# A change to a kernel

A Trainium2 kernel in raw Bass. Each change is traced through the code before it is run; then its result is given, and at the end why.

## The inputs

From the reference program:

~~~python
D_MODEL = 1024
BATCH = 1
SEQ = 512
DEPTH = 1
CHUNK = 64
EPS = 1e-6
SSM_WIDTH = 512
SSM_GROUP = 16
SSM_GROUPS = SSM_WIDTH // SSM_GROUP
SSM_STATE = 64
DT_MIN = 1e-3
DT_MAX = 1e-1
ATT_HEADS = 8
HEAD_DIM = 128
ATT_WIDTH = ATT_HEADS * HEAD_DIM
Q_BLOCK = 128
N_BRANCHES = 2
IN_SPLITS = (
    SSM_WIDTH,
    SSM_WIDTH + ATT_WIDTH,
    SSM_WIDTH + 2 * ATT_WIDTH,
    SSM_WIDTH + 3 * ATT_WIDTH,
    SSM_WIDTH + 3 * ATT_WIDTH + ATT_HEADS,
    SSM_WIDTH + 3 * ATT_WIDTH + ATT_HEADS + D_MODEL,
)
IN_COLS = SSM_WIDTH + 3 * ATT_WIDTH + ATT_HEADS + N_BRANCHES * D_MODEL
PEER_HEADS = 8
PEER_KEYS = 128
PEER_EXPERTS = PEER_KEYS * PEER_KEYS
PEER_QUERY = 256
PEER_HALF = PEER_QUERY // 2
PEER_TOPK = 16
TOKEN_BLOCK = 128
DEPTH_2 = 2
ROPE_THETA = 10000.0
NORM_EPS = 1e-6
A_HEADS = 8
A_NOPE = 64
A_ROPE = 32
A_KV_RANK = 128
A_V_DIM = 64
A_SCALE = (A_NOPE + A_ROPE) ** -0.5
IDX_HEADS = 8
IDX_DIM = 64
TOPK_MAX = 256
B_HEADS = 4
B_QK_DIM = 64
C_HEADS = 16
def setup_inputs(seed=0):
    out = dict(first_inputs(seed))
    for name, value in second_inputs(seed + 1).items():
        if name != "x":
            out[name + "_2"] = value
    return out
def setup_inputs(seed=0):
    import zlib
    import numpy as np
    out = dict(_drawn_inputs(seed))
    spreads = {}
    factors = {'mix_norm_g': 4.815,
     'ssm_a_re': 64.0,
     'ssm_a_im': 3.64,
     'ssm_log_step': 3.778,
     'ssm_b_re': 4.8,
     'ssm_b_im': 4.864,
     'ssm_c_re': 4.852,
     'ssm_c_im': 4.911,
     'q_norm_g': 8.0,
     'k_norm_g': 8.0,
     'ffn_norm_g': 6.378,
     'norm_mix_2': 4.899,
     'norm_ffn_2': 5.333,
     'norm_final_2': 8.112,
     'ev_kv_gain_2': 8.0,
     'ev_lambda_2': 4.304,
     'ev_subln_2': 22.32,
     'od_cmp_pe_2': 12.622}
    for name, (base, spread) in spreads.items():
        noise = np.random.default_rng([zlib.crc32(name.encode()), seed]).standard_normal(out[name].shape)
        drawn = base * np.exp(spread * noise) if base else spread * noise
        out[name] = __import__('jax').numpy.asarray(drawn.astype(out[name].dtype))
    for name, factor in factors.items():
        out[name] = (out[name] * factor).astype(out[name].dtype)
    return out
~~~

## The kernel

This version passes the check below. Parts that the changes do not touch are left out, as marked.

~~~python
import math
from collections import namedtuple
from contextlib import ExitStack, nullcontext
import numpy as np
import concourse.bass as bass
from concourse import mybir
F32 = mybir.dt.float32
BF16 = mybir.dt.bfloat16
F32R = mybir.dt.float32r
U32 = mybir.dt.uint32
ALU = mybir.AluOpType
ACT = mybir.ActivationFunctionType
AX = mybir.AxisListType
P = 128
T = 512
TT = T // P
# ... lines 17 to 21 left out
SSM_W, SSM_H, SSM_G, SSM_S = 512, 16, 32, 64
PAIRS = SSM_G // 2
SSM_T = SSM_W // P
FOX_H = 8
PEER_H, PEER_K, TOPK = 8, 128, 16
SLOTS = PEER_H * TOPK
DSA_H, DSA_SEL = 8, T // 4
DIFF_H = 4
# ... lines 30 to 40 left out
        self.sem = sem
# ... lines 42 to 50 left out
    def __init__(self, eng, tally, turn=None, per=0, tick=None):
        self.eng, self.tally, self.turn, self.per, self.tick = eng, tally, turn, per, tick
# ... lines 53 to 83 left out
    for _ in range(n):
# ... lines 85 to 91 left out
        self.nc, self.ctx, self.ins = nc, ctx, ins
# ... lines 93 to 100 left out
        self.causal = self.sbuf(ctx, "causal", [P, P])
        self.mask_ident = self.sbuf(ctx, "mask_ident", [P, P], BF16)
        self.mask_causal = self.sbuf(ctx, "mask_causal", [P, P], BF16)
        self.ps = ctx.enter_context(nc.psum_tensor("ps", [P, 8, T], F32))
# ... lines 105 to 110 left out
        self.dve_step = Tally(self.sem("dve_step"))
        self.dve_tick, self.pool_tick, self.sp_tick, self.act_tick = self.sem("dve_tick"), self.sem("pool_tick"), self.sem("sp_tick"), self.sem("act_tick")
    def sbuf(self, ctx, name, shape, dt=F32, at_line=False):
        self.names += 1
        gap = -self.used % LINE if at_line else 0
        if gap:
            ctx.enter_context(self.nc.sbuf_tensor(f"gap_{self.names}", [P, gap // 4], F32))
        size = math.prod(shape[1:]) * (2 if dt == BF16 else 4)
        self.used += gap + -(-size // 32) * 32
        return ctx.enter_context(self.nc.sbuf_tensor(f"{name}_{self.names}", shape, dt))
    def halves(self, ctx, name, shape):
        return Halves(ctx.sbuf(f"{name}_high", shape, at_line=True), ctx.sbuf(f"{name}_low", shape, at_line=True))
    def sem(self, name):
        self.names += 1
        return self.nc.alloc_semaphore(f"{name}_{self.names}")
    def stage(self):
        return Stage(self)
class Stage:
    def __init__(self, core):
        self.core, self.used = core, core.used
# ... lines 131 to 134 left out
    def __exit__(self, *failed):
        if not any(failed) and self.sems:
            self.core.nc.clear_and_free_semaphores(self.sems)
            self.core.nc.all_engine_barrier(sem_only=True)
        self.memory.close()
        self.core.used = self.used
    def sbuf(self, name, shape, dt=F32, at_line=False):
        return self.core.sbuf(self.memory, name, shape, dt, at_line)
    def sem(self, name):
        self.sems.append(self.core.sem(name))
        return self.sems[-1]
class Norm:
    def __init__(self, c, ctx, gain, dest, rstd=None, squares=None):
        self.c, self.gain, self.dest = c, gain, dest
# ... lines 149 to 153 left out
        self.gain_in, self.squared, self.summed, self.inverted, self.rooted, self.normed, self.high, self.low = (
            ctx.sem(n) for n in ("gain_in", "squared", "summed", "inverted", "rooted", "normed", "x_high", "x_low"))
# ... lines 156 to 194 left out
    def __init__(self, c, ctx, gain, tiles, plain=None):
# ... lines 196 to 198 left out
        self.gains_in, self.cleared, self.squared, self.high, self.low, self.summed = (
            ctx.sem(n) for n in ("next_gains_in", "cleared", "squared", "x_high", "x_low", "summed"))
# ... lines 201 to 239 left out
    def __init__(self, c, ctx, wide=True, rows=False):
        self.c, self.wide, self.rows = c, wide, rows
        self.summed, self.rooted, self.inverted = (ctx.sem(n) for n in ("rstd_summed", "rstd_rooted", "rstd_inverted"))
# ... lines 243 to 270 left out
    def __init__(self, turns, per_turn, source, kt=KD, parts=1, can_split=2):
        self.turns, self.per_turn, self.source, self.parts = turns, per_turn, source, parts
# ... lines 273 to 299 left out
class SplitAhead:
# ... lines 301 to 303 left out
        self.made = 0
# ... lines 305 to 310 left out
    def high(self, act):
        high, _, whole = self.w.flat(self.c, self.made)
        act.wait_ge(*self.w.first_in(self.c, self.made))
# ... lines 314 to 320 left out
Programs = namedtuple("Programs", "sync gpsimd tensor scalar vector slots_free")
def project(c, w, evacuate, rhs=None, ahead=None, whole=None, before={}, after={}, norm=None, between={}, unrolled=(), alternate=False):
# ... lines 323 to 326 left out
            def _(sp):
                one.sync(sp)
            @block.gpsimd
            def _(pool):
                one.gpsimd(pool)
            @block.tensor
            def _(pe):
                one.tensor(pe)
            @block.scalar
            def _(act):
                one.scalar(act)
            @block.vector
            def _(dve):
                one.vector(dve)
def project_both(c, first, second):
    with c.nc.Block() as block:
        @block.sync
        def _(sp):
            first.sync(sp)
            second.sync(sp)
        @block.gpsimd
        def _(pool):
            first.gpsimd(pool)
            second.gpsimd(pool)
        @block.tensor
        def _(pe):
            first.tensor(pe)
            second.tensor(pe)
        @block.scalar
        def _(act):
            first.scalar(act)
            second.scalar(act)
        @block.vector
        def _(dve):
            first.vector(dve)
            second.vector(dve)
def projection(c, ctx, w, evacuate, rhs=None, ahead=None, whole=None, before={}, after={}, norm=None, between={}, unrolled=(), alternate=False,
               behind=None, wait_x=None, first_bank=0):
    nc = c.nc
    rhs = c.h if rhs is None else rhs
    rhs = rhs if isinstance(rhs, list) else [rhs] * w.per_turn
    turns, per_turn, parts = w.turns, w.per_turn, w.parts
    mm_done, bank_free, high, low = (ctx.sem(n) for n in ("mm_done", "bank_free", "high", "low"))
    x_high, x_low = ctx.sem("x_high"), ctx.sem("x_low")
    if per_turn > 2 and behind is None:
        c.more_halves = c.halves(ctx, "w", [P, per_turn - 2, max(w.kt) * P])
    fresh = w.count(c)
    if ahead is not None:
        ahead.count(c)
    lag = 1 if per_turn > 2 else 0
    split_ahead = SplitAhead(c, ahead, per_turn - lag)
# ... lines 378 to 381 left out
    def turn_loop(eng, body, first=0, last=turns):
# ... lines 383 to 422 left out
        def body(i, first=0):
# ... lines 424 to 435 left out
    def tensor(pe):
# ... lines 437 to 443 left out
        def body(i):
            for b in range(per_turn):
                part, bank = b % parts, first_bank + b // parts + (per_turn // parts * (i % 2) if alternate else 0)
# ... lines 447 to 562 left out
def columns(w, turns, per_turn, col0=0):
# ... lines 564 to 568 left out
def tile_of(buf, i, per_turn, b):
    return buf[:, i * per_turn + b, :]
def project_copy(c, w, dest, ahead=None, before={}, after={}, norm=None, between={}):
    nc = c.nc
    def act(eng, i, wait_tile, bank_free, split):
        for b in range(w.per_turn):
            wait_tile(b)
            nc.scalar.activation(tile_of(dest, i, w.per_turn, b), c.ps[:, b, :], ACT.Copy).then_inc(bank_free, 1)
            split(b)
    project(c, w, {"act": act}, ahead=ahead, before=before, after=after, norm=norm, between=between)
def project_scaled(c, w, dest, ahead=None, before={}):
    nc = c.nc
    assert w.turns == 1
    with c.stage() as ctx:
        copied, scaled = ctx.sem("copied"), ctx.sem("scaled")
        def act(eng, i, wait_tile, bank_free, split):
            for b in range(w.per_turn):
                wait_tile(b)
                nc.scalar.activation(dest[:, b, :], c.ps[:, b, :], ACT.Copy).then_inc(copied, 1)
                eng.wait_ge(copied, b + 1)
                eng.sem_inc(bank_free, 1)
                split(b)
        def scale(pool):
# ... lines 592 to 596 left out
def project_add(c, w, dest, rhs, whole=None, ahead=None, before={}, next_gain=None, plain=None, first=None, ctx=None, ready=None, first_bank=0):
# ... lines 598 to 600 left out
    unrolled = ("dve",) if alternate else ()
    with c.stage() if ctx is None else nullcontext(ctx) as ctx:
        feed = None if next_gain is None else Feed(c, ctx, next_gain, tiles, plain)
        def dve(eng, i, wait_tile, bank_free):
            for b in range(tiles):
                wait_tile(b)
                d = tile_of(dest, i, tiles, b)
                nc.vector.tensor_tensor(d, d, c.ps[:, first_bank + b + (tiles * (i % 2) if alternate else 0), :], ALU.add).then_inc(bank_free, w.parts)
                if feed is not None:
                    feed.dve_tile(eng, i, b)
        def act(eng, i, wait_tile, bank_free, split):
            for b in range(tiles):
                for part in range(w.parts):
                    split(b * w.parts + part)
                hold(eng, bank_free, i * w.per_turn + (w.per_turn + (b + 1) * w.parts), c.act_tick)
                feed.act_tile(eng, i, b)
        if feed is None:
            how = dict(evacuate={"dve": dve}, before=before)
        else:
            how = dict(evacuate={"act": act, "dve": dve}, before={**before, "sp": feed.load, "dve": feed.clear}, after={"dve": feed.end})
        how.update(rhs=rhs, ahead=ahead, whole=whole, unrolled=unrolled if alternate or first is None else "all", alternate=alternate)
        if first is None:
            project(c, w, **how)
        else:
            project_both(c, first, projection(c, ctx, w, behind=first, wait_x=ready, first_bank=first_bank, **how))
def project_swiglu(c, ctx, w, dest, ahead):
# ... lines 627 to 629 left out
    scaled, gated, rescaled, made, dest_high, dest_low = (ctx.sem(n) for n in ("scaled", "gated", "rescaled", "made", "dest_high", "dest_low"))
    def act(eng, i, wait_tile, bank_free, split):
        for j in range(2):
            eng.wait_ge(scaled, i * 2 + (j + 1))
            nc.scalar.activation(gate[:, j, :], gate[:, j, :], ACT.Silu).then_inc(gated, 1)
            split(2 * j)
            eng.wait_ge(made, i * 2 + (j + 1))
            high_half(nc, tile_of(dest.high, i, 2, j), gate[:, j, :]).then_inc(dest_high, 1)
            split(2 * j + 1)
    def dve(eng, i, wait_tile, bank_free):
        v = nc.vector
        for j in range(2):
            wait_tile(2 * j)
            eng.wait_ge(dest_low, i * 2 + (j + 1))
            v.tensor_tensor(gate[:, j, :], c.rstd[:, :], c.ps[:, 2 * j, :], ALU.mult).then_inc(scaled, 1)
# ... lines 645 to 649 left out
            v.tensor_tensor(gate[:, j, :], gate[:, j, :], c.ps[:, 2 * j + 1, :], ALU.mult).then_inc(made, 1)
            eng.wait_ge(made, i * 2 + (j + 1))
            eng.sem_inc(bank_free, 1)
            eng.wait_ge(dest_high, i * 2 + (j + 1))
            low_half(v, tile_of(dest.low, i, 2, j), gate[:, j, :], tile_of(dest.high, i, 2, j)).then_inc(dest_low, 1)
    def invert(dve):
        dve.sem_inc(dest_low, 2)
        late.invert(dve)
        late.wait(dve)
    def ready(pe, b, x):
# ... lines 660 to 671 stand in the diff
        def act(eng, i, wait_tile, bank_free, split):
            for b in range(per_turn):
                wait_tile(b)
                if turned(i, b):
                    nc.scalar.activation(raw[:, b, :], c.ps[:, b, :], ACT.Copy).then_inc(copied, 1)
                split(b)
        def pe(eng, i, b, bank_free):
            if not turned(i, b):
                return
            eng.wait_ge(copied, i * per_turn + (b + 1))
            nc.tensor.matmul(c.ps[:, 4 + b, :], table(i, b)[0][:, :], raw[:, b, :], start=True, stop=True).then_inc(swapped, 1)
        def dve(eng, i, wait_tile, bank_free):
            for b in range(per_turn):
                if not turned(i, b):
                    wait_tile(b)
                    nc.vector.tensor_tensor(dest(i, b), c.ps[:, b, :], c.rstd[:, :], ALU.mult).then_inc(bank_free, 1)
                    continue
# ... lines 689 to 700 stand in the diff
    def __init__(self, w, outputs, buffers=None, first=ROWS_N):
        self.split, self.split_at, self.can_split = 0, 0, 1
        self.view = w.rearrange("(k p) n -> p k n", p=P)
        pieces = []
# ... lines 705 to 714 left out
        for col, n, dest, func in pieces:
# ... lines 716 to 726 left out
        return sum(n for _, _, n, _, _ in self.chunks[j])
# ... lines 728 to 757 left out
def project_rows(c, w, beside={}, ahead=None, late=None, added=None):
# ... lines 759 to 764 left out
    ctx = c.stage()
# ... lines 766 to 772 left out
    with nc.Block() as block:
# ... lines 774 to 789 left out
        def _(pool):
            if w.begun is not None:
                w.begun.low(pool)
            if w.split:
                pool.wait_ge(c.early_low.sem, w.split_at)
                pool.sem_inc(low, w.split)
            for j in range(w.split, n_chunks):
                pool.wait_ge(high, j + 1)
                if added is not None and j == w.split:
                    pool.wait_ge(added.added_up, added.n_sums)
                low_half(nc.gpsimd, w_low[j], whole(j), w_high[j]).then_inc(low, 1)
            split_ahead.low(pool)
# ... lines 802 to 822 left out
        def _(act):
# ... lines 824 to 844 left out
            for j in range(n_chunks):
                for t in range(TT):
                    act.wait_ge(mm_done, TT * j + t + 1)
                    for x, (at, _, n, (name, to), func) in enumerate(w.chunks[j][:w.used[j]]):
                        dest, found = w.buffers[name][:, t, to:to + n], c.ps[:, t, at:at + n]
# ... lines 850 to 863 left out
        def _(dve):
            if added is not None:
                added.dve(dve)
            if late is not None:
                late.invert(dve)
            if "dve" in beside:
                beside["dve"](dve)
    ctx.__exit__()
def ffn_weights(w_gate, w_up, w_down):
    gate, up, down = (w.rearrange("(k p) n -> p k n", p=P) for w in (w_gate, w_up, w_down))
# ... lines 874 to 876 left out
    def part(i, b):
# ... lines 878 to 880 left out
def ffn(c, weights, next_gain, ahead=None, plain=None):
# ... lines 882 to 884 left out
        first, ready = project_swiglu(c, ctx, w_gate_up, a, w_down)
        project_add(c, w_down, c.xT, a, ahead=ahead, next_gain=next_gain, plain=plain, first=first, ctx=ctx, ready=ready, first_bank=4)
# ... lines 887 to 896 left out
            def _(pe):
                late.sum(pe)
                for t in range(TT):
                    for h in range(2):
                        if t == TT - 1:
                            pe.wait_ge(copied[h], 1)
                        for k in range(4):
                            tr = nc.tensor.transpose(c.ps[:, bank(t, h), k * P:(k + 1) * P], gained[:, 4 * h + k, t * P:(t + 1) * P], c.ident[:, :])
                        tr.then_inc(transposed, 1)
            @block.scalar
            def _(act):
                late.root(act)
                late.wait(act)
                for t in range(TT):
                    act.wait_ge(transposed, 2 * t + 1)
                    nc.scalar.activation(rows[:, t, 0:T], c.ps[:, bank(t, 0), :], ACT.Identity, scale=c.rstd_rows[:, t:t + 1]).then_inc(copied[0], 1)
            @block.vector
            def _(dve):
                late.invert(dve)
                late.wait(dve)
                for t in range(TT):
                    dve.wait_ge(transposed, 2 * t + 2)
                    nc.vector.tensor_scalar(rows[:, t, T:D], c.ps[:, bank(t, 1), :], c.rstd_rows[:, t:t + 1], None, ALU.mult).then_inc(copied[1], 1)
            @block.sync
            def _(sp):
                for t in range(TT):
                    for h in range(2):
                        sp.wait_ge(copied[h], t + 1)
                    sp.dma_start(out_rows[:, t, :], rows[:, t, :]).then_inc(stored, 16)
                sp.wait_ge(stored, 16 * TT)
def attention(c, turns, units, scale, staging, sinks, lag=3, whole=None):
    nc = c.nc
    steps = [(u, t) for u in range(len(units)) for t in range(TT)]
# ... lines 930 to 936 left out
    width = [P * (t + 1) for t in range(TT)]
# ... lines 938 to 942 left out
        scored, topped, exped, summed, normed = (ctx.sem(x) for x in ("scored", "topped", "exped", "inverted", "normed"))
        p_used, pt_act, pt_dve, pv_done, o_read = (ctx.sem(x) for x in ("p_used", "pt_act", "pt_dve", "pv_done", "o_read"))
        staged = {s: ctx.sem(f"staged{s}") for s in slots}
        scaled = ctx.sem("scaled")
# ... lines 947 to 962 left out
            def _(sp):
                sp.sem_inc(pv_done, n_units)
                def body(i):
                    for s in sorted(slots, key=lambda s: last_user[s]):
                        hold(sp, pv_done, i * n_units + (last_user[s] + 1), c.sp_tick)
                        for dest, source in staging[s](i):
                            sp.dma_start(dest, source).then_inc(staged[s], 16)
                loop(sp, body)
            if whole is not None:
                @block.gpsimd
                def _(pool):
                    for u in range(n_units):
                        pool.wait_ge(qk_high, u + 1)
                        low_half(nc.gpsimd, q_low[:, u % 2, :, :], whole(u), q_high[:, u % 2, :, :]).then_inc(qk_low, 1)
# ... lines 977 to 1113 left out
def paired_attention(c, pairs, beside=None, spare=None):
    nc = c.nc
    n_pairs = len(pairs)
    steps = [(p, t) for p in range(n_pairs) for t in range(TT)]
# ... lines 1118 to 1121 left out
    width = [P * (t + 1) for t in range(TT)]
# ... lines 1123 to 1137 left out
        scored, topped, exped, summed, inverted, normed_pool, normed_dve = (ctx.sem(x) for x in ("scored", "topped", "exped", "summed", "inverted", "normed_pool", "normed_dve"))
        turned, moved_act, moved_dve, weighed, o_read = (ctx.sem(x) for x in ("turned", "moved_act", "moved_dve", "weighed", "o_read"))
        def wait_moved(eng, last, engine=None):
# ... lines 1141 to 1234 left out
            def _(pool):
                for s, (p, t) in enumerate(steps):
                    for a in range(2):
                        if not on_dve(t, a):
                            pool.wait_ge(summed if mixed else inverted, s + 1)
                            of = probs[s % p_bufs][:, a, 0:width[t]]
                            nc.gpsimd.tensor_scalar(of, of, inverse[:, s % p_bufs, a:a + 1], None, ALU.mult).then_inc(normed_pool, 1)
# ... lines 1242 to 1293 left out
        zeroed, set_up, squared, summed, rooted, inverted, high, split, widened, normed = (
            ctx.sem(n) for n in ("zeroed", "set_up", "squared", "summed", "rooted", "inverted", "high", "split", "widened", "normed"))
# ... lines 1296 to 1396 left out
        self.zed, self.exped, self.logged, self.ready, self.summed, self.copied, self.cum_low, self.moved = (
            ctx.sem(n) for n in ("zed", "exped", "logged", "ready", "summed", "copied", "cum_low", "moved"))
# ... lines 1399 to 1409 left out
        self.c.nc.scalar.activation(e, e, ACT.Exp, scale=-1.0).then_inc(self.exped, 1)
# ... lines 1411 to 1416 left out
    def pe(self, pe):
        pe.wait_ge(self.ready, 1)
        for t in range(TT):
            mm = self.c.nc.tensor.matmul(self.c.ps[0:FOX_H, 4, t * P:T], self.z[:, t, :], self.minus_tri[:, 0:T - t * P],
                                         start=(t == 0), stop=(t == TT - 1), skip_group_check=True)
        mm.then_inc(self.summed, 1)
# ... lines 1423 to 1447 left out
        self.S = [ctx.sbuf(n, [P, PAIRS, SPANS]) for n in ("s_re", "s_im")]
# ... lines 1449 to 1457 left out
        tables = SsmTables(ctx, ygT)
# ... lines 1459 to 1462 left out
        self.c, self.gain, self.rows, self.scaled = c, gain, rows, scaled
# ... lines 1464 to 1518 left out
def entry(c, A, tb, w_u, w_qk, room):
    nc = c.nc
    with c.stage() as ctx:
# ... lines 1522 to 1527 left out
        rows, scaled = (room[:, at:at + KD, :].rearrange("p (t two) n -> p t (two n)", two=2) for at in (0, KD))
# ... lines 1529 to 1534 left out
        given, steps = spare[:, 0:3 * P].rearrange("j (x n) -> j x n", n=P), spare[:, 3 * P:3 * P + 2]
        expanded, given_turned, given_moved = (ctx.sem(n) for n in ("expanded", "given_turned", "given_moved"))
        norm.masks_set = masks_set
        GROUPS = KD + 2
# ... lines 1539 to 1698 left out
        def act(eng, i, wait_tile, bank_free, split):
            for b in range(SSM_T):
                wait_tile(b)
                nc.scalar.activation(tb.phases[:, b, :].rearrange("p (r s) -> p s r", r=PH), c.ps[:, b, :].rearrange("p (s r) -> p s r", r=PH), ACT.Copy
                                     ).then_inc(bank_free, 1)
                eng.wait_ge(bank_free, 2 * SSM_T - SSM_T + b + 1)
                eng.sem_inc(u_out, 1)
                split(b)
                if b >= 1:
                    move(eng, (2 * b - 2, 2 * b - 1))
# ... lines 1709 to 1843 left out
        project_copy(c, w_qk, qkT, ahead, before={"dve": sweeps}, after={"sp": lambda sp: sp.wait_ge(y_saved, 16 * 4)},
                     between={1: {"pe": fill, "act": move}, 4: {"act": band}, 6: {"pe": outputs, "act": gelus}})
# ... lines 1846 to 1851 left out
        part = ctx.sbuf("part", [P, 2, T])
# ... lines 1853 to 1867 left out
        def act(eng, i, wait_tile, bank_free, split):
            for b in range(3):
                wait_tile(b)
                if b == 0:
                    eng.wait_ge(mixed_done, i + 1)
                nc.scalar.activation(sig[:, b, :], c.ps[:, b, :], ACT.Sigmoid).then_inc(bank_free, 1)
                split(b)
            split(3)
            eng.wait_ge(mixed_done, i + 2)
            high_half(nc, tile_of(mixed_halves.high, i, 1, 0), mixed[:, :]).then_inc(mixed_high, 1)
# ... lines 1878 to 1896 left out
        first = projection(c, ctx, w_merge, {"act": act, "dve": dve, "pe": yg_ready}, [c.h, c.h, yg, yg], w_out, before={"pe": start, "act": yg_high_half, "dve": yg_low_half},
                           after={"dve": lambda eng: eng.wait_ge(mixed_low, KD)})
        project_add(c, w_out, c.xT, mixed_halves, ahead=ahead, first=first, ctx=ctx, ready=ready, first_bank=4)
# ... lines 1900 to 1915 left out
        qkT = ctx.sbuf("qkT", [P, 2 * FOX_H, T])
# ... lines 1917 to 1932 left out
RING = 4
# ... lines 1934 to 1942 left out
    per_turn = 4
# ... lines 1944 to 1975 left out
        self.turned, self.added, self.squared, self.summed, self.high, self.low = (ctx.sem(n) for n in ("turned", "added", "squared", "summed", "x_high", "x_low"))
# ... lines 1977 to 1994 left out
    def act(self, act):
        c = self.c
        act.wait_ge(c.gains_in.sem, c.gains_in.n)
        for k in range(KD):
            act.wait_ge(self.added, k + 1)
            c.nc.scalar.activation(rounded(c.h.high[:, k, :]), c.xT[:, k, :], ACT.Identity, scale=c.gains[:, k:k + 1]).then_inc(self.high, 1)
            c.nc.scalar.activation(self.squares[k], c.xT[:, k, :], ACT.Square).then_inc(self.squared, 1)
# ... lines 2002 to 2046 left out
HC = 2 * PEER_H
def peer_scores(c, w_query, gain, sub_keys, route, room, ahead):
    nc = c.nc
    per_turn = w_query.per_turn
# ... lines 2051 to 2054 left out
        keysT = ctx.sbuf("keysT", [P, HC, P])
# ... lines 2056 to 2138 left out
        self.best = ctx.sbuf("best", [P, PEER_H, TOPK])
# ... lines 2140 to 2143 left out
        self.tables = ctx.sbuf("tables", [P, 3, TOPK])
# ... lines 2145 to 2166 left out
        for first, last in CAND_RUNS:
# ... lines 2168 to 2178 left out
    def experts(self, step, dve, t, between=None):
# ... lines 2180 to 2244 left out
        keys_set, turned, moved, first_pool, first_dve, second_made, summed, copied = (
            ctx.sem(n) for n in ("keys_set", "turned", "moved", "first_pool", "first_dve", "second_made", "summed", "copied"))
# ... lines 2247 to 2441 left out
def peer_experts(c, uT, uv, route, h_row, ring, room, next_gain, ahead):
# ... lines 2443 to 2460 left out
    with c.stage() as ctx:
# ... lines 2462 to 2485 left out
        with nc.Block() as block:
# ... lines 2487 to 2538 left out
                def step(r, b, more):
                    if more(RING - 1):
                        hold(pool, used, r * PER + (b + 2), c.pool_tick)
                        half, y = b // QUAD % 2, b % QUAD
                        if y == 0:
                            n = sum(more(RING - 1 + k) for k in range(QUAD))
                            nc.gpsimd.tensor_copy(idx_now[:, half, 0:n], route.idx[:, bass.ds(r * PER + (b + RING - 1), n)]).then_inc(idx_set, 1)
                            hold(pool, idx_set, r * (PER // QUAD) + (b // QUAD + 1), c.pool_tick)
                        gather((b + RING - 1) % RING, idx_now[:, half, y:y + 1])
                turns(pool, step)
            @block.tensor
            def _(pe):
# ... lines 2551 to 2554 left out
                def score(r, n):
# ... lines 2556 to 2697 left out
class RopeTables:
    def __init__(self, c, ctx, dims):
        self.c, self.dims = c, dims
        self.of = {dim: (ctx.sbuf("swap", [P, P]), ctx.sbuf("cos", [P, T]), ctx.sbuf("sin", [P, T])) for dim in dims}
        self.tables_in, self.scaled = ctx.sem("tables_in"), ctx.sem("tables_scaled")
    def load(self, sp):
        for dim in self.dims:
            for table, name in zip(self.of[dim], ("swap", "cos", "sin")):
                sp.dma_start(table[:, :], self.c.ins[f"c_{name}{dim}"]).then_inc(self.tables_in, 16)
    def scale(self, dve, late):
        dve.wait_ge(self.tables_in, 48 * len(self.dims))
        late.wait_wide(dve)
        for dim in self.dims:
            for table in self.of[dim][1:]:
                self.c.nc.vector.tensor_tensor(table[:, :], table[:, :], self.c.rstd[:, :], ALU.mult).then_inc(self.scaled, 1)
        dve.wait_ge(self.scaled, 2 * len(self.dims))
# ... lines 2714 to 2717 left out
A_SCALE = (64 + 32) ** -0.5
# ... lines 2719 to 2732 left out
def even_mix(c, A, w, ahead, oT):
    nc = c.nc
    w_in = A["ev_w_in"][0]
    with c.stage() as ctx:
        vb = ctx.sbuf("vb", [P, TT, T])
        rope = RopeTables(c, ctx, (64, 32))
        tables = rope.of
        add_mask = ctx.sbuf("add_mask", [P, TT, T], BF16)
        krope = ctx.sbuf("krope", [P, T])
        qrT = ctx.sbuf("qrT", [P, 2, T])
        knT = ctx.sbuf("knT", [P, DSA_H // 2, T])
        values = ctx.sbuf("values", [P, TT, DSA_H * 64])
        with c.stage() as choosing:
            score = choosing.sbuf("score", [P, TT, T])
            left = {t: choosing.sbuf(f"left{t}", [P, P * (t + 1)])[:, :] for t in range(2, TT)}
# ... lines 2748 to 2763 stand in the diff
                angles = [tables[64], tables[32], tables[32], tables[32]] + [tables[64]] * 4
                scales = [1.0, 1.0, A_SCALE, A_SCALE] + [1.0] * 4
                given = latents_before["dve"]
                latents_before["dve"] = lambda dve: (lam.dve(dve), given(dve))
# ... lines 2768 to 2775 stand in the diff
            subln = tile_norm(c, norming, oT, 4, DIFF_H, A["ev_subln"][0], 1.0 - LAM_INIT, work)
            project_scaled(c, w["nope"], qnT, w["out"], before=subln)
        def pair(j):
            half = lambda b: slice(64 * b, 64 * b + 64)
            rows = lambda b: slice(32 * (2 * (j % 2) + b), 32 * (2 * (j % 2) + b) + 32)
            return dict(scores=lambda b: [(qnT[half(b), j, :], knT[half(b), j, :]), (qrT[rows(b), j // 2, :], krope[rows(b), :])],
                        mask=lambda t: add_mask[:, t, 0:P * (t + 1)], v=lambda b, x: values[:, x, (2 * j + b) * 64:(2 * j + b) * 64 + 64], gate=None,
                        out=lambda b: c.ps[half(b), 7, :], first=True, last=True, sink=oT[:, j, :])
# ... lines 2784 to 2786 left out
class Lambda:
# ... lines 2788 to 2792 left out
    def load(self, sp):
        sp.dma_start(self.lam[:, :, :], self.given.partition_broadcast(P)).then_inc(self.lam_in, 16)
    def dve(self, dve):
# ... lines 2796 to 2800 left out
        step(v.tensor_tensor(self.both[:, :, :], self.lam[:, 0::2, :], self.lam[:, 1::2, :], ALU.mult))
        v.tensor_reduce(self.dots[:, :], self.both[:, :, :], AX.X, ALU.add).then_inc(self.dotted, 1)
        dve.wait_ge(self.exped, 1)
        step(v.scalar_tensor_tensor(self.minus[:, :], self.dots[:, 1:2], -LAM_INIT, self.dots[:, 0:1], ALU.add, ALU.subtract))
    def act(self, act):
        act.wait_ge(self.dotted, 1)
        self.c.nc.scalar.activation(self.dots[:, :], self.dots[:, :], ACT.Exp).then_inc(self.exped, 1)
# ... lines 2808 to 2815 stand in the diff
        sp.dma_start(self.w_uk[:, :, :], self.given[0].rearrange("(j two) d c -> (two d) j c", two=2)).then_inc(self.up_in, 16)
        sp.dma_start(self.w_uv[:, :, :], self.given[1].rearrange("h c d -> c h d")).then_inc(self.up_in, 16)
    def pe(self, pe, part):
        c, mm = self.c, self.c.nc.tensor.matmul
        if part == 0:
            pe.wait_ge(self.up_in, 32)
            for j in range(4):
                tr = c.nc.tensor.transpose(c.ps[:, 4, j * P:(j + 1) * P], self.w_uk[:, j, :], c.ident[:, :])
            tr.then_inc(self.turned, 1)
        elif part == 1:
            pe.wait_ge(self.moved, 1)
            for j in range(4):
                for two in range(2):
                    r = slice(64 * two, 64 * two + 64)
                    made = mm(c.ps[r, self.banks[j], :], self.w_ukT[:, j, r], self.keysT[:, :], start=True, stop=True)
                made.then_inc(self.made, 1)
        else:
            for t in range(TT):
                pe.wait_ge(self.copied, t + 1)
                mm(c.ps[:, self.banks[t], :], self.keysT[:, t * P:(t + 1) * P], self.w_uv[:, :, :].rearrange("p h d -> p (h d)"), start=True, stop=True).then_inc(self.made, 1)
    def act(self, act, part):
        c, copy = self.c, self.c.nc.scalar.activation
        if part == 0:
            act.wait_ge(self.turned, 1)
            copy(self.w_ukT[:, :, :], c.ps[:, 4, :].rearrange("p (j c) -> p j c", j=4), ACT.Copy).then_inc(self.moved, 1)
        elif part == 1:
            for j in range(4):
                act.wait_ge(self.made, j + 1)
                copy(self.knT[:, j, :], c.ps[:, self.banks[j], :], ACT.Copy, scale=A_SCALE).then_inc(self.copied, 1)
        else:
            for t in range(TT):
# ... lines 2847 to 2853 stand in the diff
    with c.stage() as ctx:
        qkT = ctx.sbuf("qkT", [P, 2 * DIFF_H, T])
        beside_tiles = 2 * DIFF_H - 2
        def lead(dve):
            take_best(c, Chain(dve, c.dve_step), score, best, left, tiles, 0)
# ... lines 2859 to 2866 stand in the diff
                n, of = rest[s - 1]
                take_best(c, Chain(dve, c.dve_step), score, best, left, of, n)
            elif s == DIFF_H * TT - 1:
                choose_keys(c, dve, score, best, left, add_mask)
        def head(s):
            half = lambda m: slice(64 * m, 64 * m + 64)
            return dict(scores=lambda m: [(qkT[half(m), s, :], qkT[half(m), s + DIFF_H, :])], mask=None, v=lambda m, j: vb[:, j, s * P:(s + 1) * P],
# ... lines 2874 to 2876 left out
def latents(c, ctx, gain, ckv, keysT):
# ... lines 2878 to 2885 left out
    def act_first(act):
        for t in range(TT):
            nc.scalar.activation(squares[:, t, :], ckv[:, t, :], ACT.Square, accum_out=rstd[:, t:t + 1]).then_inc(squared, 1)
# ... lines 2889 to 2891 left out
    def dve_part(dve):
# ... lines 2893 to 2898 left out
        for t in range(TT):
            nc.vector.scalar_tensor_tensor(ckv[:, t, :], ckv[:, t, :], rstd[:, t:t + 1], gains[:, :], ALU.mult, ALU.mult).then_inc(normed, 1)
    def turn(pe):
        pe.wait_ge(normed, TT)
        pe.wait_ge(banks_read, 1)
        for t in range(TT):
            tr = nc.tensor.transpose(c.ps[:, 0, t * P:(t + 1) * P], ckv[:, t, :], c.ident[:, :])
        tr.then_inc(turned, 1)
    def copy(act):
        act.sem_inc(banks_read, 1)
        act.wait_ge(turned, 1)
# ... lines 2910 to 2964 stand in the diff
    for t, eight, after, before in of:
        step.mark(v.max(eight, before))
    step.wait()
    for t, eight, after, before in of:
        step.mark(v.match_replace(after, eight, before, LOWEST))
    step.wait()
def choose_keys(c, dve, score, best, left, add_mask):
# ... lines 2972 to 2998 left out
def odd_mix(c, A, w, ahead):
    nc = c.nc
    w_in = A["od_w_in"][0]
    with c.stage() as ctx:
        oT = ctx.sbuf("oT", [P, KD, T])
# ... lines 3004 to 3033 left out
def compressed(c, A, w, qT, kT, order, pcT, vcr, projections):
# ... lines 3035 to 3037 left out
    with c.stage() as ctx:
# ... lines 3039 to 3062 left out
        padded, made, biased, hid, spread_done, kv_made, kv_done, pe_turned, pe_moved = (
# ... lines 3064 to 3070 left out
            def _(sp):
                for z in range(2):
                    for b in range(2):
                        for after in range(2):
                            sp.dma_start(tokens[half(after), z, 2 * b:2 * b + 2, 0:T - after], source[z][half(b), 0:2, after:T]).then_inc(tokens_in[z], 16)
            @block.gpsimd
            def _(pool):
                nc.gpsimd.memset(tokens[:, :, 4, :], 0.0).then_inc(padded, 1)
                nc.gpsimd.memset(hidden[:, :, :, :, :], 0.0).then_inc(padded, 1)
                split_ahead.low(pool)
# ... lines 3081 to 3168 left out
def nsa_attention(c, qT, kT, vs, vw, order, pcT, vcr, oT):
    TILES = NSA_HPG
    def pair(i, j, kind):
        half = lambda b: slice(64 * b, 64 * b + 64)
        tile = TILES * i + j
        made = dict(scores=lambda b: [(qT[half(b), tile, :], kT[half(b), i + 2 + 2 * kind, :])], mask=None,
# ... lines 3175 to 3186 left out
def constants():
    row, token = np.arange(P), np.arange(T)
    made = {
# ... lines 3190 to 3225 left out
def kernel(**inputs):
# ... lines 3227 to 3236 left out
    ins = {name: nc.dram_tensor(f"in_{name}_dram", a.shape, mybir.dt.from_np(a.dtype), kind="ExternalInput").ap() for name, a in arrays.items()}
# ... lines 3238 to 3241 left out
~~~

## The check

Each version is built for the chip and then run in the instruction-level simulator with its race detector on. The run must end, and the outputs must be finite and agree with the reference within bounds. A version can fail by a data race, a semaphore race, a deadlock, NaN or inf, wrong values, a read of memory that it has not written, or a refusal by the build. The simulator fills memory that was never written with NaN and refuses most reads of bytes that still belong to an earlier tile.

## Change 1, to the kernel above

~~~diff
--- before.py
+++ after.py
@@ -660,12 +660,12 @@
         pe.wait_ge(dest_low, 2 + x + 1)
     return projection(c, ctx, w, {"act": act, "dve": dve}, ahead=ahead, before={"pe": late.sum, "act_zero": late.root, "dve": invert},
                       after={"dve": lambda eng: eng.wait_ge(dest_low, 2 * w.turns + 2)}), ready
-def project_rope(c, w, tables, scales, dest, ahead=None, before={}, after={}, beside=None, unturned=None):
+def project_rope(c, w, tables, scales, dest, ahead=None, before={}, after={}, beside=None, unturned=None, first=None):
     nc = c.nc
     per_turn = w.per_turn
     with c.stage() as ctx:
         raw = ctx.sbuf("raw", [P, per_turn, T])
-        part = ctx.sbuf("part", [P, per_turn, T])
+        part = ctx.sbuf("part", [P, 2, T])
         copied, swapped, scaled = ctx.sem("copied"), ctx.sem("swapped"), ctx.sem("scaled")
         table = tables if callable(tables) else lambda i, b: tables[b]
         turned = lambda i, b: unturned is None or i * per_turn + b < unturned
@@ -689,12 +689,16 @@
                 scale = scales(i, b) if callable(scales) else scales[b]
                 eng.wait_ge(swapped, i * per_turn + (b + 1))
                 nc.vector.scalar_tensor_tensor(dest(i, b), c.ps[:, b, :], scale, table(i, b)[1][:, :], ALU.mult, ALU.mult).then_inc(scaled, 1)
-                nc.vector.scalar_tensor_tensor(part[:, b, :], c.ps[:, 4 + b, :], scale, table(i, b)[2][:, :], ALU.mult, ALU.mult).then_inc(scaled, 1)
+                nc.vector.scalar_tensor_tensor(part[:, b % 2, :], c.ps[:, 4 + b, :], scale, table(i, b)[2][:, :], ALU.mult, ALU.mult).then_inc(scaled, 1)
                 eng.wait_ge(scaled, i * (2 * per_turn) + (2 * b + 2))
-                nc.vector.tensor_tensor(dest(i, b), dest(i, b), part[:, b, :], ALU.add).then_inc(bank_free, 1)
+                nc.vector.tensor_tensor(dest(i, b), dest(i, b), part[:, b % 2, :], ALU.add).then_inc(bank_free, 1)
                 if beside is not None:
                     beside(eng, i * per_turn + b)
-        project(c, w, {"act": act, "pe": pe, "dve": dve}, ahead=ahead, before=before, after=after, unrolled=("all" if unturned is not None else () if beside is None else ("dve",)))
+        how = dict(ahead=ahead, before=before, after=after, unrolled=("all" if unturned is not None else () if beside is None else ("dve",)))
+        if first is None:
+            project(c, w, {"act": act, "pe": pe, "dve": dve}, **how)
+        else:
+            project_both(c, first, projection(c, ctx, w, {"act": act, "pe": pe, "dve": dve}, behind=first, **how))
 ROWS_N = 256
 class RowWeights:
     per_turn = 2
@@ -2748,16 +2752,16 @@
             left[1] = score[:, 0, 0:2 * P]
             best = c.sum_squares[:, 0:TT * 8].rearrange("p (t n) -> p t n", n=8)
             lam = Lambda(c, choosing, A["ev_lambda"][0])
+            iw = choosing.sbuf("iw", [P, TT, DSA_H])
+            ckv = left[3].rearrange("p (t n) -> p t n", n=P)
+            ikT, keysT = (add_mask[:, 2 * x:2 * x + 2, :].rearrange("p t n -> p (t n)").bitcast(F32) for x in range(2))
+            up = KeysAndValues(c, choosing, A["ev_w_uk"][0], A["ev_w_uv"][0], keysT, knT, values)
             with c.stage() as scoring:
-                ckv, iw = scoring.sbuf("ckv", [P, TT, P]), scoring.sbuf("iw", [P, TT, DSA_H])
-                keysT = scoring.sbuf("keysT", [P, T])
-                up = KeysAndValues(c, scoring, A["ev_w_uk"][0], A["ev_w_uv"][0], keysT, knT, values)
                 w["rows"].buffers = [ckv, iw, vb]
                 with c.stage() as norming:
                     added = AddRows(c, norming, by_rows(oT), [score[:, t, :] for t in range(TT)] + [knT[:, t, :] for t in range(TT)])
                     project_rows(c, w["rows"], {"sp": lambda sp: (rope.load(sp), lam.load(sp), up.load(sp)), "pe": added.widen, "dve": lambda dve: rope.scale(dve, added)}, w["shared"],
                                  added, added)
-                ikT = scoring.sbuf("ikT", [P, T])
                 iqT = oT[:, 0:DSA_H // 2, :]
                 latents_before, latents_after = latents(c, scoring, A["ev_kv_gain"][0], ckv, keysT)
                 dests = [ikT[:, :], krope[:, :], qrT[:, 0, :], qrT[:, 1, :]] + [iqT[:, b, :] for b in range(4)]
@@ -2768,8 +2772,7 @@
                 latents_before["act_zero"] = lam.act
                 project_rope(c, w["shared"], lambda i, b: angles[4 * i + b], lambda i, b: scales[4 * i + b], lambda i, b: dests[4 * i + b], w["qk"],
                              latents_before, latents_after, unturned=len(dests))
-                index_scores(c, iqT, ikT, iw, score, best, left, up)
-            differential(c, w, tables[64], vb, oT, lam, score, best, left, add_mask)
+            differential(c, w, tables[64], vb, oT, lam, score, best, left, add_mask, lambda ctx: index_scores(c, ctx, iqT, ikT, iw, score, best, left, up, oT[:, 4:8, :]))
         qnT = ctx.sbuf("qnT", [P, DSA_H // 2, T])
         with c.stage() as norming:
             work = norming.sbuf("work", [P, DIFF_H, T])
@@ -2808,8 +2811,8 @@
 class KeysAndValues:
     def __init__(self, c, ctx, w_uk, w_uv, keysT, knT, values):
         self.c, self.given, self.keysT, self.knT, self.values = c, (w_uk, w_uv), keysT, knT, values
-        self.w_uk, self.w_ukT = (ctx.sbuf(n, [P, 4, P]) for n in ("w_uk", "w_ukT"))
-        self.w_uv = ctx.sbuf("w_uv", [P, DSA_H, 64])
+        self.w_uk, self.w_ukT = (values[:, t, :].rearrange("p (j n) -> p j n", n=P) for t in range(2))
+        self.w_uv = values[:, TT - 1, :].rearrange("p (h d) -> p h d", d=64)
         self.up_in, self.turned, self.moved, self.made, self.copied = (ctx.sem(n) for n in ("up_in", "up_turned", "up_moved", "made", "copied"))
         self.banks = (5, 6, 7, 4)
     def load(self, sp):
@@ -2847,7 +2850,7 @@
                 act.wait_ge(self.made, 4 + t + 1)
                 copy(self.values[:, t, :], c.ps[:, self.banks[t], :], ACT.Copy).then_inc(self.copied, 1)
             act.wait_ge(self.copied, 4 + TT)
-def differential(c, w, rope64, vb, oT, lam, score, best, left, add_mask):
+def differential(c, w, rope64, vb, oT, lam, score, best, left, add_mask, index):
     nc = c.nc
     rounds = DSA_SEL // 8
     tiles = range(2, TT)
@@ -2859,8 +2862,10 @@
         def beside_queries(dve, n):
             if n < beside_tiles:
                 take_best(c, Chain(dve, c.dve_step), score, best, left, tiles, n + 1)
+        scoring = c.stage()
         project_rope(c, w["qk"], [rope64] * 4, lambda i, b: lam.of_turn[:, i:i + 1] if isinstance(i, int) else lam.of_turn[:, bass.ds(i, 1)],
-                     lambda i, b: tile_of(qkT, i, 4, b), w["nope"], {"dve": lead}, beside=beside_queries)
+                     lambda i, b: tile_of(qkT, i, 4, b), w["nope"], {"dve": lead}, beside=beside_queries, first=index(scoring))
+        scoring.__exit__()
         rest = [(n, tiles) for n in range(beside_tiles + 1, beside_tiles + 5)] + [(n, [t]) for n in range(beside_tiles + 5, rounds) for t in tiles]
         def beside(dve, s):
             if 1 <= s <= len(rest):
@@ -2910,55 +2915,53 @@
         nc.scalar.activation(keysT[:, :], c.ps[:, 0, :], ACT.Copy).then_inc(copied, 1)
         act.wait_ge(copied, 1)
     return {"sp": sp_part, "act_first": act_first, "act": act_part, "dve": dve_part}, {"pe": turn, "act": copy}
-def index_scores(c, iqT, ikT, iw, score, best, left, up):
+def index_scores(c, ctx, iqT, ikT, iw, score, best, left, up, relus):
     assert DSA_SEL // 8 == 2 * DSA_H
     nc = c.nc
     IH = DSA_H
     width = [P * (t + 1) for t in range(TT)]
-    with c.stage() as ctx:
-        relus = ctx.sbuf("relus", [P, 4, T])
-        weights = ctx.sbuf("weights", [P, TT, IH])
-        made, rectified, summed = ctx.sem("made"), ctx.sem("rectified"), ctx.sem("summed")
-        steps = [(t, h) for t in range(1, TT) for h in range(IH)]
-        with nc.Block() as block:
-            @block.tensor
-            def _(pe):
-                for n, (t, h) in enumerate(steps):
-                    if n >= 4:
-                        pe.wait_ge(rectified, n - 3)
-                    r = slice(64 * (h % 2), 64 * (h % 2) + 64)
-                    nc.tensor.matmul(c.ps[:, n % 4, 0:width[t]], iqT[r, h // 2, t * P:(t + 1) * P], ikT[r, 0:width[t]],
-                                     start=True, stop=True).then_inc(made, 1)
-                    if h == IH // 2:
-                        up.pe(pe, t - 1)
-            @block.scalar
-            def _(act):
-                for n, (t, h) in enumerate(steps):
-                    if n >= 1 and steps[n - 1][1] == IH // 2 + 1:
-                        up.act(act, t - 1)
-                    act.wait_ge(made, n + 1)
-                    if n >= 4:
-                        act.wait_ge(summed, n - 3)
-                    nc.scalar.activation(relus[:, n % 4, 0:width[t]], c.ps[:, n % 4, 0:width[t]], ACT.Relu, scale=64 ** -0.5).then_inc(rectified, 1)
-            @block.vector
-            def _(dve):
-                v = nc.vector
-                step = Chain(dve, c.dve_step)
-                step(v.tensor_scalar(weights[:, :, :], iw[:, :, :], float(IH) ** -0.5, None, ALU.mult))
-                for n, (t, h) in enumerate(steps):
-                    dve.wait_ge(rectified, n + 1)
-                    s, factor = score[:, t, 0:width[t]], weights[:, t, h:h + 1]
-                    if h == 0:
-                        v.tensor_scalar(s, relus[:, n % 4, 0:width[t]], factor, None, ALU.mult).then_inc(summed, 1)
-                    else:
-                        dve.wait_ge(summed, n)
-                        v.scalar_tensor_tensor(s, relus[:, n % 4, 0:width[t]], factor, s, ALU.mult, ALU.add).then_inc(summed, 1)
-                    if h == IH - 1:
-                        dve.wait_ge(summed, n + 1)
-                        last = score[:, t, t * P:(t + 1) * P]
-                        step(v.tensor_tensor(last, last, c.causal[:, :], ALU.add))
-                    if t >= 2:
-                        take_best(c, step, score, best, left, [1], n - IH)
+    weights = ctx.sbuf("weights", [P, TT, IH])
+    made, rectified, summed = ctx.sem("made"), ctx.sem("rectified"), ctx.sem("summed")
+    steps = [(t, h) for t in range(1, TT) for h in range(IH)]
+    def tensor(pe):
+        for n, (t, h) in enumerate(steps):
+            if n >= 4:
+                pe.wait_ge(rectified, n - 3)
+            r = slice(64 * (h % 2), 64 * (h % 2) + 64)
+            nc.tensor.matmul(c.ps[:, n % 4, 0:width[t]], iqT[r, h // 2, t * P:(t + 1) * P], ikT[r, 0:width[t]],
+                             start=True, stop=True).then_inc(made, 1)
+            if h == IH // 2:
+                up.pe(pe, t - 1)
+        pe.wait_ge(rectified, len(steps))
+    def scalar(act):
+        for n, (t, h) in enumerate(steps):
+            if n >= 1 and steps[n - 1][1] == IH // 2 + 1:
+                up.act(act, t - 1)
+            act.wait_ge(made, n + 1)
+            if n >= 4:
+                act.wait_ge(summed, n - 3)
+            nc.scalar.activation(relus[:, n % 4, 0:width[t]], c.ps[:, n % 4, 0:width[t]], ACT.Relu, scale=64 ** -0.5).then_inc(rectified, 1)
+    def vector(dve):
+        v = nc.vector
+        step = Chain(dve, c.dve_step)
+        step(v.tensor_scalar(weights[:, :, :], iw[:, :, :], float(IH) ** -0.5, None, ALU.mult))
+        for n, (t, h) in enumerate(steps):
+            dve.wait_ge(rectified, n + 1)
+            s, factor = score[:, t, 0:width[t]], weights[:, t, h:h + 1]
+            if h == 0:
+                v.tensor_scalar(s, relus[:, n % 4, 0:width[t]], factor, None, ALU.mult).then_inc(summed, 1)
+            else:
+                dve.wait_ge(summed, n)
+                v.scalar_tensor_tensor(s, relus[:, n % 4, 0:width[t]], factor, s, ALU.mult, ALU.add).then_inc(summed, 1)
+            if h == IH - 1:
+                dve.wait_ge(summed, n + 1)
+                last = score[:, t, t * P:(t + 1) * P]
+                step(v.tensor_tensor(last, last, c.causal[:, :], ALU.add))
+            if t >= 2:
+                take_best(c, step, score, best, left, [1], n - IH)
+    def nothing(eng):
+        pass
+    return Programs(nothing, nothing, tensor, scalar, vector, nothing)
 def take_best(c, step, score, best, left, tiles, n):
     v = c.nc.vector
     of = [(t, best[:, t, :], left[t], left[t] if n else score[:, t, 0:P * (t + 1)]) for t in tiles]
~~~

### Trace

1. Hunks in order.
 - `project_rope` gains `first=None`, and `part` shrinks from `[P, per_turn, T]` to `[P, 2, T]`.
 - `part` is indexed with `b % 2`. With `first`, the body goes through `project_both(c, first, projection(c, ctx, w, ..., behind=first, **how))`.
 - `even_mix`: `iw` and `up` move to `choosing`; `ckv` becomes a view of `left[3]`; `ikT` and `keysT` become float32 views of `add_mask`. `index_scores` goes to `differential` as a callable, with `oT[:, 4:8, :]` as `relus`.
 - `KeysAndValues`: `w_uk`, `w_ukT`, `w_uv` become views of `values[:, 0]`, `[:, 1]`, `[:, 3]`.
 - `differential`: opens `scoring = c.stage()`, passes `first=index(scoring)`, then calls `scoring.__exit__()`.
 - `index_scores`: three engine functions returned as `Programs`, the block gone, and `pe.wait_ge(rectified, len(steps))` added.

2. `part[:, b % 2, :]`. At b=0 the add reads slot 0. At b=2 a multiply writes slot 0. Both are VectorE, and four instructions lie between, with `eng.wait_ge(scaled, ...)` among them. Could the write overtake the read? The Trainium skill states that the VectorE queue is strict FIFO and that the next op starts after the pipe empties. At b=1 the wait on `scaled` counts multiplies that VectorE issued after the b=0 add, so the write-after-read is kept. The read-after-write is covered by `scaled` reaching `8i + 2b + 2`. Slot reuse is fine.

3. `ckv` in `left[3]`: 512 float32 per partition, rearranged to 4 by 128. Its last reader is `turn` in `latents`, inside the shared `project_rope`, which ends before `differential`. `left[3]` is first written as a scratch tile by `lead` with n=0, which comes after. `take_best(..., [1], ...)` inside the index part touches only `left[1]`, which is `score[:, 0, 0:256]`. No clash.

4. `ikT` and `keysT`: two rows of 512 bf16 make 2048 bytes, which bitcast to 512 float32. `ikT` is written through `dests[0]`, `keysT` by `copy`, both before the index part. `add_mask` takes its mask in `choose_keys`, called at `s == DIFF_H * TT - 1`, much later. Good.

5. `values` as weights. `up.load` fills `values[:, 0]` and `[:, 3]`, while `AddRows` uses `score` and `knT` only. Part 0 moves the transpose to `values[:, 1]`. In part 2 ScalarE writes `values[:, 0]` at `made >= 5`; `w_uk` was last read in part 0. It writes `[:, 1]` at 6; part 1 ended at made 4. It writes `[:, 3]` at 8, after the fourth matmul has read `w_uv`. The aliasing holds.

6. PSUM between the two programs. The index part uses banks 0-3 and, through `up.banks`, 4-7. The new second projection writes banks 0-3 and 4+b. The last `up.act(act, 2)` runs before step t=3, h=6 and ends with `act.wait_ge(self.copied, 4 + TT)`. `rectified` reaches 24 only after that, and PE waits for 24. Banks are clear.

7. `relus` in `oT[:, 4:8, :]`: four rows of 512. `iqT` is `oT[:, 0:4, :]`. The row input was consumed in `project_rows`. The attention sinks come later. Disjoint.

8. Stages. `index(scoring)` is evaluated as an argument, so `weights` and the semaphores are allocated before `project_rope` opens its stage. Exit order is inner stage, then `scoring`. LIFO holds.

9. Weight halves of the second projection. The printed lines are:
 `if per_turn > 2 and behind is None:`
 `    c.more_halves = c.halves(ctx, "w", [P, per_turn - 2, max(w.kt) * P])`
 For `w["qk"]`, `tile_of(qkT, i, 4, b)` and `[rope64] * 4` give per_turn 4, so two halves beyond the common pair are needed. Who allocates them now? `behind` is the index `Programs`, so the condition is false. In the other uses of `behind`, `first` is itself a `projection` made in the same ctx (merge, with banks 0-3; swiglu, with `2 * j + 1` up to 3), so it has just allocated `more_halves`. The index `Programs` allocates nothing; its ctx gets only `weights`.

10. What does `c.more_halves` name then? The last assignment was by the shared `project_rope`, which has no `first`. That ctx was a stage within it, and `self.memory.close()` has returned the bytes. The attribute is not reset on any printed line.

11. Does the stale place overlap live tiles? Measure from the end of `choosing`, in KiB per partition. In the shared pass: latent buffers of X (lines left out), `raw` 8, `part` 4, then halves. With kt 8 these are 2 * 1024 * 4 = 8 high and 8 low, so 12+X to 28+X. In the qk pass: `qkT` is 8 * 2 = 16, `weights` about 0.1, `raw` 16.1 to 24.1, `part` 24.1 to 28.1. They are apart only if X exceeds 16. The printed uses of X, `squares` `[P, TT, P]`-like at 2, `rstd` and `gains`, suggest about 3. So high is near 15 to 23 and low near 23 to 31.

12. Follow turn 0. Weight b=2 has its high half at about 15 to 19, and PE reads it for the matmul of b=2. ScalarE, once tile b=0 is done, runs `activation(raw[:, b, :], c.ps[:, b, :], ACT.Copy)` into 16.1 to 18.1. `wait_tile(0)` orders this after the matmuls of b=0 only; nothing printed orders it after those of b=2. The write meets an unordered read. Likewise the low halves written by GpSimd for turn 1 cover `part`, which VectorE writes and reads in turn 0 under `swapped` and `scaled`; neither semaphore gates GpSimd. Late `qkT` tiles lie near the high half too. Had the accesses fallen in some lucky order, the weights would still be replaced by projected data.

13. `slots_free` is `nothing(eng)`; its use is on left-out lines, and nothing is concluded from it.

14. The aliases of steps 3 to 7 hold. The missing allocation of `more_halves` behind a program that is not a projection stands: the qk projection would work in freed memory beneath `raw`, `part` and `qkT`. The first consequence expected is the race detector reporting a conflict between weight-half accesses and those tiles; wrong values would follow otherwise. Hidden lines that pick the halves differently are the remaining way to pass.

Verdict before the run: it fails with a data race (chance of passing: 13 in 100).

### Result

The version failed with a data race.

~~~text
RaceCondition: Single-core race (core 0)
READ(weights_399) without proper synchronization with prior op WRITE(w_high_396) which is Activation instruction #1205, but this READ is only synchronized with Activation instructions through #1197.
Prior Instruction I-13145 : ACT Activation wait:S[mm_done_408]>=3 out=[dt.float32r@w_high_396_set:[[2048, 128], [1, 1024]]] in=[dt.float32@w_ring_5_set+2048:[[4096, 128], [1, 1024]], 0, 1, 0] func=ActivationFunctionType.Copy  update:S[high_410]++1
Current Instruction I-13301 : DVE TensorScalarPtr wait:S[summed_402]>=20 out=[dt.float32@score_338_set+1536:[[2048, 128], [1, 512]]] in=[dt.float32@room_203_set+2048:[[4096, 128], [1, 512]], dt.float32@weights_399_set+28:[[32, 128], [1, 1]], dt.float32@score_338_set+1536:[[2048, 128], [1, 512]]] op0=AluOpType.mult reverse0=False op1=AluOpType.add reverse1=False apply_transpose=False is_tensor_scalar_addr=False is_scalar_tensor_tensor=True is_tensor_tensor_scan=False negate_second_output=False  update:S[summed_402]++1
~~~

## Trying a fix

Step 9 found it. `w_high_396` is the shared pass's freed half; the qk pass's ScalarE split, at `mm_done_408` 3, writes it over `weights_399`, which VectorE still reads at `summed_402` 20. `project_rope` must allocate its own pair; in `projection` the other followers would stop sharing theirs.

~~~diff
--- before.py
+++ after.py
@@ -699,4 +699,5 @@
             project(c, w, {"act": act, "pe": pe, "dve": dve}, **how)
         else:
+            c.more_halves = c.halves(ctx, "w", [P, per_turn - 2, max(w.kt) * P])
             project_both(c, first, projection(c, ctx, w, {"act": act, "pe": pe, "dve": dve}, behind=first, **how))
 ROWS_N = 256
~~~

The halves now lie in the same stage as `raw` and `part`, above `qkT` and `weights`, so no live tile shares their bytes. Space should hold: the halves were allocated in this pass before the change too, and `part` gives back 4 KiB against small `weights` and `iw` tiles. The risk is a second race, hidden so far, where the left-out lines treat `behind` specially while the index part is still running on VectorE. Chance of passing: 85 in 100.

The patched version passed the check.

The pass confirms that the missing pair was the fault and that it fits in memory; the patched version was not run on a chip. It cures the fault, adds no wait and gives up none of the change, at the cost of the pair's space in the qk pass. "in `projection` the other followers would stop sharing theirs" holds only if the `behind` test is dropped outright. No other printed place shows the slip.

## Why change 1 failed

The rule is the checker's: a read must be ordered after an earlier write of the same bytes by another engine. Before the change `project_rope` had no `first`, so `behind` was `None` and the qk pass allocated its own halves in its own open stage. The Trainium skill's architecture page calls unsynchronised access to the same memory a real hazard, so a chip could take weight data as score factors (not run).

The trace in hindsight. The forecast was right. Step 9 decided it, and step 10 named the stale tile. Step 12 traced `raw` and `part` instead of the reported `weights`, which step 11 had listed; those pairs are unreported, and the patched version has no such aliases.

False: step 2, "the next op starts after the pipe empties": the skill page adds that an op not held starts earlier. Step 3, "touches only `left[1]`": `take_best` also writes `best[:, 1, :]` and reads `score`. Step 5, "`AddRows` uses `score` and `knT` only": the printed call also passes `by_rows(oT)`. Step 9, "its ctx gets only `weights`": also three semaphores.

The X near 3 of step 11, and the GpSimd and ordering claims of step 12, rested on left-out lines; the first result settles the overlap with the high half.

To carry over. When a new caller passes a `behind` program that is not a projection, check who allocated the shared buffers that `behind` makes the callee skip, and whether that stage is still open.
